# A change to a kernel

A Trainium2 kernel in Tile. Each change is traced through the code before it is run; then its result is given, and at the end why.

## The inputs

From the reference program:

~~~python
D_MODEL = 1024
BATCH = 1
SEQ = 128
DEPTH = 1
DEC_BATCH = 1
DEC_SEQ = 512
PAST_LEN = 256
GRID_W = 64
POS_BASE = 10000.0
EPS = 1e-6
HG_HEADS = 4
HG_DK = 128
HG_DV = 128
HG_WIDTH = HG_HEADS * HG_DV
HG_CHUNK = 16
SG_GROUPS = 4
SG_WIDTH = 512
SG_GROUP_DIM = SG_WIDTH // SG_GROUPS
SG_CHUNK = 128
POOL_WINDOWS = (2, 4, 8, 16)
POOL_WIDTH = 512
POOL_GROUP_DIM = POOL_WIDTH // len(POOL_WINDOWS)
N_BRANCH = 3
IN_COLS = 5 * HG_WIDTH + 2 * SG_WIDTH + POOL_WIDTH + N_BRANCH * D_MODEL
D_FF = 2816
CONV_WIDTH = 3
N_MOD = 6
kernel_name = "hybrid_hgrn2_sgmlp_pool_diffusion_step"
_drawn_inputs = setup_inputs
def setup_inputs(seed: int = 0) -> dict:
    key = jax.random.key(seed)
    ks = jax.random.split(key, 32)
    f32 = jnp.float32
    nrm = lambda k, shape, s: jax.random.normal(k, shape, f32) * s
    D = D_MODEL
    return {
        'x_prompt': nrm(ks[0], (BATCH, SEQ, D), 1.0),
        'x_sample': nrm(ks[1], (DEC_BATCH, DEC_SEQ, D), 1.0),
        'c': nrm(ks[2], (DEC_BATCH, D), 1.0),
        'state_hgrn': nrm(ks[3], (DEC_BATCH, DEPTH, 2, HG_HEADS, HG_DK, HG_DV), 0.5),
        'c_ctx': nrm(ks[4], (D,), 1.0),
        'norm_mix': 1.0 + nrm(ks[5], (DEPTH, D), 0.05),
        'norm_ffn': 1.0 + nrm(ks[6], (DEPTH, D), 0.05),
        'w_ada': nrm(ks[7], (DEPTH, D, N_MOD * D), 0.5 * D ** -0.5),
        'b_ada': nrm(ks[8], (DEPTH, N_MOD * D), 0.02),
        'w_in': nrm(ks[9], (DEPTH, D, IN_COLS), D ** -0.5),
        'lb_logits': nrm(ks[10], (DEPTH, 2, HG_WIDTH), 0.5),
        'hg_norm': 1.0 + nrm(ks[11], (DEPTH, HG_DV), 0.05),
        'w_branch_hg': nrm(ks[12], (DEPTH, HG_WIDTH, D), HG_WIDTH ** -0.5),
        'w_branch_sg': nrm(ks[13], (DEPTH, SG_WIDTH, D), SG_WIDTH ** -0.5),
        'w_branch_pool': nrm(ks[14], (DEPTH, POOL_WIDTH, D), POOL_WIDTH ** -0.5),
        'w_out': nrm(ks[15], (DEPTH, D, D), D ** -0.5),
        'sg_norm': 1.0 + nrm(ks[16], (DEPTH, SG_WIDTH), 0.05),
        'sg_w': nrm(ks[17], (DEPTH, SG_GROUPS, SG_CHUNK, SG_CHUNK), SG_CHUNK ** -0.5),
        'sg_b': 1.0 + nrm(ks[18], (DEPTH, SG_GROUPS, SG_CHUNK), 0.1),
        'pool_w': nrm(ks[19], (DEPTH, len(POOL_WINDOWS), POOL_GROUP_DIM, POOL_GROUP_DIM), POOL_GROUP_DIM ** -0.5),
        'pool_scale': 1.0 + nrm(ks[20], (DEPTH, POOL_WIDTH), 0.1),
        'ffn_up': nrm(ks[21], (DEPTH, D, 2 * D_FF), D ** -0.5),
        'ffn_conv_w': nrm(ks[22], (DEPTH, CONV_WIDTH, 2 * D_FF), CONV_WIDTH ** -0.5),
        'ffn_conv_b': nrm(ks[23], (DEPTH, 2 * D_FF), 0.02),
        'ffn_down': nrm(ks[24], (DEPTH, D_FF, D), D_FF ** -0.5),
        'final_norm': 1.0 + nrm(ks[25], (D,), 0.05),
    }
def setup_inputs(seed=0):
    import zlib
    import numpy as np
    out = dict(_drawn_inputs(seed))
    spreads = {}
    factors = {'state_hgrn': 25.202,
     'norm_ffn': 4.078,
     'hg_norm': 8.0,
     'sg_norm': 8.0,
     'sg_b': 5.271,
     'pool_scale': 4.014,
     'ffn_conv_b': 8.0}
    for name, (base, spread) in spreads.items():
        noise = np.random.default_rng([zlib.crc32(name.encode()), seed]).standard_normal(out[name].shape)
        drawn = base * np.exp(spread * noise) if base else spread * noise
        out[name] = __import__('jax').numpy.asarray(drawn.astype(out[name].dtype))
    for name, factor in factors.items():
        out[name] = (out[name] * factor).astype(out[name].dtype)
    return out
~~~

## The kernel

This version passes the check below. Parts that the changes do not touch are left out, as marked.

~~~python
from contextlib import ExitStack
import numpy as np
import concourse.bass as bass
import concourse.tile as tile
from concourse import mybir
from concourse._compat import with_exitstack
F32 = mybir.dt.float32
F32R = mybir.dt.float32r
I32 = mybir.dt.int32
AF = mybir.ActivationFunctionType
ALU = mybir.AluOpType
PSUM = bass.MemoryType.PSUM
P = 128
D = 1024
KD = D // P
TS, TP = 512, 128
T = TS + TP
NT = T // P
HALF = T // 2
GAP = 4
TF = T + GAP
H = TF // 2
DFF = 2816
NFF = DFF // P
HK = KD // 2
WBUFS = 9
NH = 4
# ... lines 28 to 31 left out
OFF_Q, OFF_FF, OFF_FB, OFF_ZI, OFF_ZG, OFF_ZU, OFF_ZV, OFF_ZP, OFF_GATE = (
# ... lines 33 to 36 left out
for _n, _w in (("c", 16), ("norm_mix", 8), ("norm_ffn", 8), ("hg_norm", 1), ("sg_norm", 4),
# ... lines 38 to 41 left out
def level_view(t, lo, n, m):
    a = t[:]
    return bass.AP(a.tensor, a.offset + lo, [list(a.ap[0]), [2 * m, n // (2 * m)], [m + T, 2], [1, m]])
def sibling_view(t, first, step, x, n, m):
    a = t[:]
    return bass.AP(a.tensor, a.offset + first, [list(a.ap[0]), [2, n // (2 * m)], [step, 2], [0, m]])
@with_exitstack
def block_kernel(ctx: ExitStack, tc, x_prompt, x_sample, state, w_ada, w_in, w_bhg, w_bsg,
                 w_bpool, w_out, ffn_up, ffn_down, final_norm, sg_b, params, sg_wT, pool_w,
# ... lines 51 to 53 left out
    ctx.enter_context(tc.manual_schedule(engines={mybir.EngineType.PE}))
    def pool(stack, name, bufs=1, space=None, side="left"):
        kw = {"side": side}
        if space is not None:
            kw = {"space": space}
        return stack.enter_context(tc.tile_pool(name=name, bufs=bufs, reuse_waits="tile", **kw))
    keep = pool(ctx, "keep")
    small = pool(ctx, "small", bufs=4)
    wpool = pool(ctx, "wpool")
    mpool = pool(ctx, "mpool")
    h1st = ExitStack()
    hpool = pool(h1st, "hpool")
    dram = ctx.enter_context(tc.tile_pool(name="dram", bufs=1, space=bass.MemoryType.DRAM))
# ... lines 67 to 76 stand in the diff
    rowsr = spool.tile([16, 2, 512], F32R, name="rowsr")
    rtabr, rselr = rowsr[:, 0, :], rowsr[:, 1, :].rearrange("p (i t) -> p i t", i=4)
    ctab = spool.tile([P, 512], F32, name="ctab")
    pk = keep.tile([P, NPK], F32, name="pk")
    ident = keep.tile([P, P], F32, name="ident")
    def par(name, i=0, n=1):
        a = PK[name][0] + i
        return pk[:, a:a + n]
    negh, lbe, lbr = (keep.tile([P, 8], F32, name=n) for n in ("negh", "lbe", "lbr"))
    nc.gpsimd.memset(negh[:], -0.5)
    nc.scalar.activation(lbe[:], negh[:], AF.Sigmoid)
    def rsqrt_mean(out, ss, n, eps=EPS):
        nc.gpsimd.tensor_scalar(out, ss, 1.0 / n, eps, op0=ALU.mult, op1=ALU.add)
        nc.gpsimd.tensor_tensor(out, out, negh[:, :ss.shape[-1]], op=ALU.pow)
    def split(hi, lo, src):
        nc.scalar.activation(hi, src, AF.Copy)
        nc.vector.tensor_tensor(lo, src, hi.bitcast(F32), op=ALU.subtract)
    def wraw(parts, nk, pl=None, bufs=4):
        raw = (pl or wpool).tile([P, 1024], F32, tag="raw", name="raw", bufs=bufs)
        n = sum(src.shape[-1] for _, src in parts)
        dst = raw[:, 0:nk * n].rearrange("p (a b) -> p a b", a=nk)
        for c0, src in parts:
            nc.sync.dma_start(dst[:, :, c0:c0 + src.shape[-1]], src)
        return dst
    def wpair(raw):
        nk, n = raw.shape[1:]
        return tuple(wpool.tile([P, 1024], F32R, tag="w", name=name, bufs=WBUFS)[:, 0:nk * n]
                     .rearrange("p (a b) -> p a b", a=nk) for name in ("wh", "wl"))
    def wsplit(raw):
# ... lines 106 to 111 stand in the diff
        return (w, ((n * 512, 512),), 2 * q, 2)
    def unit_parts(u):
        w, spans, k0, nk = u
        at, parts = 0, []
        for c0, n in spans:
# ... lines 117 to 129 stand in the diff
            + [rows_unit(w_out, n, q) for n in range(2) for q in range(4)]
            + [rows_unit(ffn_down, n, q) for n in range(2) for q in range(NFF // 2)])
    planned, fetched = iter(plan), []
    def fetch(n):
        while len(fetched) < n:
            u = next(planned, None)
            if u is None:
                return
            fetched.append((u, wsplit(wraw(unit_parts(u), u[3]))))
    def unit(u, ahead=2):
        fetch(1)
        got, ws = fetched.pop(0)
        assert got[1:] == u[1:] and got[0] is u[0]
        fetch(ahead)
        return ws
    def mm3(out, ws, xs, first, last, more=False):
        (wh, wl), (xh, xl) = ws, xs
        nc.tensor.matmul(out, lhsT=wh, rhs=xh, start=first, stop=False, skip_group_check=more)
        nc.tensor.matmul(out, lhsT=wh, rhs=xl, start=False, stop=False, skip_group_check=more)
        nc.tensor.matmul(out, lhsT=wl, rhs=xh, start=False, stop=last, skip_group_check=more)
    now, due = [0], []
    def later(n, fn):
        at = now[0] + n
        i = sum(d <= at for d, _ in due)
        due.insert(i, (at, fn))
    def tick():
        now[0] += 1
        while due and due[0][0] <= now[0]:
            due.pop(0)[1]()
    def drain():
        while due:
            due.pop(0)[1]()
    def features(ps, ws, xs, spans, nk=KD):
        for i, (a, b) in spans:
            for k in range(nk):
                mm3(ps[:, i, 0:b - a], ws(k) if callable(ws) else tuple(w[:, k, :] for w in ws),
                    tuple(x[:, k, a:b] for x in xs), k == 0, k == nk - 1)
                if k % 2 == 1:
                    tick()
    def tokens(w, n, xs, tile_, done, ahead=True):
        ws = [unit(rows_unit(w, n, q), 0) for q in range(4)]
        for i in range(NT):
            ps = tile_()
            for k in range(KD):
                mm3(ps, tuple(t[:, k, i * P:(i + 1) * P] for t in xs), tuple(w[:, k % 2, :] for w in ws[k // 2]),
                    k == 0, k == KD - 1)
                if k == KD - 1:
                    done(i, ps)
                if k % 2 == 1:
                    if i == NT - 1 and ahead:
                        fetch(min(k // 2 + 1, 3))
                    tick()
# ... lines 182 to 204 left out
    cs = keep.tile([P, KD, 32], F32, name="cs")
    nc.gpsimd.memset(cs[:], 0.0)
    def ada(raw, k0, ps, mixed=True):
        nk, n = raw.shape[1:]
        for k in range(nk):
            w = raw[:, k, :].rearrange("p (a g c) -> p g a c" if mixed else "p (g a c) -> p g a c", g=4, c=32)
            for g in range(4):
                tile_ = slice(32 * g, 32 * g + 32)
                nc.tensor.matmul(ps[tile_, 0:n // 4], lhsT=cs[:, k0 + k, :], rhs=w[:, g], start=(k0 + k == 0),
                                 stop=(k0 + k == KD - 1), tile_position=(0, 32 * g))
    sc1, sh1, sc2, sh2 = (keep.tile([P, KD, 2], F32, name=n) for n in ("sc1", "sh1", "sc2", "sh2"))
# ... lines 216 to 222 left out
    def set_shift(sh, base, j, t):
        n = t.shape[1]
        nc.vector.tensor_tensor(sh[:, j:j + n, :], t, wide(par("b_ada", base * KD + j, n)), op=ALU.add)
    def set_scale(sc, base, gain, j, t):
        n = t.shape[1]
        jj = base * KD + j
        nc.vector.tensor_tensor(sc[:, j:j + n, :], t, wide(b1[:, jj:jj + n]), op=ALU.add)
        nc.vector.tensor_tensor(sc[:, j:j + n, :], sc[:, j:j + n, :], wide(par(gain, j, n)), op=ALU.mult)
    gscr = dram.tile([2, 2, D], F32, name="gscr")
    def load_gate(pl, n):
        g = pl.tile([P, 2, D], F32, tag="gbc", name="gbc", bufs=1)
        a = gscr[:]
        nc.sync.dma_start(g[:], bass.AP(a.tensor, a.offset + n * 2 * D, [[0, P], [D, 2], [1, D]]))
        return g
# ... lines 237 to 254 stand in the diff
        nc.vector.tensor_tensor(xts[i][:, 512:], xts[i][:, 512:], ctab[:], op=ALU.add)
    def factor(i):
        ss = small.tile([P, 1], F32, name="ss")
        nc.scalar.activation(junk[:], xts[i][:], AF.Square, accum_out=ss[:])
        rs[i] = small.tile([P, 1], F32, name="rs")
        rsqrt_mean(rs[i][:], ss[:], D)
    def scaled(i):
        xns[i] = spool.tile([P, D], F32, tag="xn", name="xn", bufs=3)
        nc.vector.tensor_scalar(xns[i][:], xts[i][:], rs[i][:], None, op0=ALU.mult)
    def transpose1(i):
        pts[i] = [psA.tile([P, 4, P], F32, tag="zv", name="pt", bufs=6) for hf in range(2)]
        for k in range(KD):
            nc.tensor.transpose(pts[i][k // 4][:, k % 4, :], xns[i][:, k * P:(k + 1) * P], ident[:])
    def transposed1(i, halves=(0, 1)):
        for hf in halves:
            copy = (nc.scalar.copy, nc.vector.tensor_copy)[hf]
            copy(xnT[:, hf * 4:hf * 4 + 4, i * P:(i + 1) * P], pts[i][hf][:])
    def conditioning():
        csig = keep.tile([P, 16], F32, name="csig")
        nc.scalar.activation(csig[:], par("c", 0, 16), AF.Sigmoid)
        nc.vector.tensor_tensor(cs[:, :, 0:2], par("c", 0, 16).rearrange("p (k v) -> p k v", v=2),
                                csig[:].rearrange("p (k v) -> p k v", v=2), op=ALU.mult)
        nc.vector.tensor_scalar(b1[:], par("b_ada", 0, 48), 1.0, None, op0=ALU.add)
    def mod1():
        for k in range(KD):
            ps = psB.tile([P, 64], F32, tag="ada", name="ps_ada", bufs=2)
            for half in range(2):
                ada(araw.pop(0), 4 * half, ps)
# ... lines 283 to 288 left out
                yield
    mods = mod1()
    with tc.manual_schedule(engines={mybir.EngineType.Activation, mybir.EngineType.DVE, mybir.EngineType.Pool}):
        nc.scalar.activation(rowsr[:], rows_[:], AF.Copy)
        pps = [psA.tile([P, 512], F32, tag="zv", name="pp", bufs=6) for i in range(4)]
# ... lines 294 to 322 left out
        ws = wh, wl
# ... lines 324 to 331 left out
    zv_ps = {i: psA.tile([P, 512], F32, tag="zv", name=f"zv{i}", bufs=6) for i in range(5)}
    for k in range(KD):
        if k % 2 == 0 and k:
            ws = wsplit(wzv[k // 2])
        if k + 3 < KD:
            load_mod(k + 3)
        if k % 2 == 0 and k + 2 < KD:
            load_zv(k // 2 + 1)
        if k == KD - 2:
# ... lines 341 to 343 left out
        for i in range(NT):
            tok = slice(i * P, (i + 1) * P)
            if k:
                mm3(zv_ps[i][:], tuple(x[:, k, tok] for x in hx), tuple(w[:, k % 2, :] for w in ws), False, k == KD - 1)
            elif i == 0:
                for x, w in ((0, 0), (0, 1), (1, 0)):
                    for r in range(NT):
                        nc.tensor.matmul(zv_ps[r][:], lhsT=hx[x][:, k, r * P:(r + 1) * P], rhs=ws[w][:, k % 2, :],
                                         start=(x + w == 0), stop=False)
            if i == 1:
                next(mods, None)
                next(mods, None)
    lb = keep.tile([P, 8], F32, name="lb")
    lb1 = keep.tile([P, 8], F32, name="lb1")
    tc.keep_in_program_order(nc.vector.tensor_tensor(lbe[:], par("lb", 0, 8), par("lb", 0, 8), op=ALU.subtract))
    nc.gpsimd.memset(lbr[:], float(np.e))
    nc.gpsimd.tensor_tensor(lbe[:], lbr[:], lbe[:], op=ALU.pow)
    nc.vector.reciprocal(lbr[:], lbe[:])
    nc.vector.tensor_tensor(lbe[:], lbe[:], lbr[:], op=ALU.mult)
    nc.vector.tensor_tensor(lb[:], lbe[:], lbe[:], op=ALU.subtract)
    nc.vector.tensor_scalar(lb1[:], lb[:], -1.0, 1.0, op0=ALU.mult, op1=ALU.add)
    for i in range(NT):
        nc.scalar.activation(vsg[:, i, :], zv_ps[i][:], AF.Gelu_apprx_tanh)
        ss = small.tile([P, 1], F32, name="ss")
        nc.scalar.activation(junk[:, :512], vsg[:, i, :], AF.Square, accum_out=ss[:])
        rs = small.tile([P, 1], F32, name="rs")
# ... lines 370 to 443 stand in the diff
            s = s2
            m *= 2
# ... lines 446 to 488 stand in the diff
                    elif m == 3:
                        set_shift(sh2, 3, 0, per_feature(ps, KD))
                    else:
                        set_scale(sc2, 4, "norm_ffn", 0, per_feature(ps, KD))
# ... lines 493 to 507 stand in the diff
    oh = (og.tile([P, NH, T], F32R, name="ohgh"), og.tile([P, NH, T], F32R, name="ohgl"))
    hzst = ExitStack()
    hz = pool(hzst, "hz", side="right")
    hst = ExitStack()
    hp = pool(hst, "hp", side="right")
# ... lines 513 to 520 stand in the diff
        q = hz.tile([P, T], F32, tag="q", name="q", bufs=1)
        tot = hz.tile([P, 2, T], F32, tag="tot", name="tot", bufs=2)
        xk = hz.tile([P, 2, T], F32, tag="xk", name="xk", bufs=2)
        gz = hz.tile([P, T], F32, tag="gz", name="gz", bufs=2)
        def sig():
            return hz.tile([P, T], F32, tag="sig", name="sig", bufs=2)
        def forget(ps, d):
            at = slice(d * NH + h, d * NH + h + 1)
            for to, sign, bias in ((tot[:, 1 - d, :], 1.0, lb[:, at]), (xk[:, d, :], -1.0, 0.0)):
                sg = sig()
                nc.scalar.activation(halves(sg[:]), ps[:, :, 0:HALF], AF.Sigmoid, scale=sign)
                nc.scalar.activation(to, sg[:], AF.Identity, scale=lb1[:, at], bias=bias)
        def silu(ps, dst, scale):
            sg = sig()
            nc.scalar.activation(halves(sg[:]), ps[:, :, 0:HALF], AF.Sigmoid)
            nc.vector.scalar_tensor_tensor(halves(dst[:]), ps[:, :, 0:HALF], scale, halves(sg[:]),
                                           op0=ALU.mult, op1=ALU.mult)
        silu(z_cols(OFF_Q + h * P), q, float(P) ** -0.5)
        forget(z_cols(OFF_FF + h * P), 0)
        forget(z_cols(OFF_FB + h * P), 1)
        silu(z_cols(OFF_ZG + h * P), gz, 1.0)
        return q, tot, xk, gz
    def head(h, q, tot, xk, gz):
# ... lines 544 to 549 left out
        nc.vector.tensor_tensor(xq[:], tot[:], q[:].rearrange("p (a t) -> p a t", a=1).to_broadcast([P, 2, T]),
                                op=ALU.mult)
        kd = hp.tile([P, T], F32, tag="kd", name="kd", bufs=2)
        nc.vector.tensor_tensor(kd[:], xk[:, 0, :], xk[:, 1, :], op=ALU.add)
        def scores(ck, rhs):
            px = aux_tile("scores")
            for i in range(NT):
                nc.tensor.matmul(px[:, i, :], lhsT=ck[:, i * P:(i + 1) * P], rhs=rhs(i), start=True, stop=True)
            return px
        at = hp.tile([P, NT, P], F32, tag="at", name="at")
        yield 3
        px = scores(kd, lambda i: q[:, i * P:(i + 1) * P])
# ... lines 562 to 564 left out
        for n, m in enumerate(LEVELS):
# ... lines 566 to 570 left out
            px = scores(ck, lambda i: level_view(xq, i * P, P, m))
# ... lines 572 to 577 left out
            ev, od = (bass.AP(a.tensor, a.offset + o, [list(a.ap[0]), [2, 2 * x]]) for o in (0, 1))
# ... lines 579 to 582 left out
        for d, chunks in enumerate(((0, 1, 2, 4), (1, 2, 3, 4))):
            px = aux_tile("kt")
# ... lines 585 to 619 left out
        nc.vector.tensor_tensor(o[:], po[:, 0:NT, :],
                                rs[:].rearrange("p (i a) -> p i a", a=1).to_broadcast([P, NT, P]), op=ALU.mult)
        yield 6
        pt = aux_tile("ot")
        for i in range(NT):
            nc.tensor.transpose(pt[:, i, :], o[:, i, :], ident[:])
        og_ = hp.tile([P, T], F32, tag="kd", name="og_", bufs=2)
        nc.vector.scalar_tensor_tensor(og_[:].rearrange("p (i t) -> p i t", i=NT), pt[:, 0:NT, :],
                                       par("hg_norm"), gz[:].rearrange("p (i t) -> p i t", i=NT),
                                       op0=ALU.mult, op1=ALU.mult)
        split(oh[0][:, h, :], oh[1][:, h, :], og_[:])
    ready = []
    LEVEL_TICKS = (3, 3, 3, 3, 2, 2, 2)
    def all_heads():
        for h in range(NH):
            while len(ready) <= h:
                yield 1
            yield from head(h, *ready[h])
    steps = all_heads()
    def step():
        n = next(steps, None)
        if n is not None:
            later(n, step)
    step()
    for h in range(NH):
        ready.append(head_inputs(h))
    gates = []
    for tag in ("tot", "xk"):
        g = hz.tile([P, 2, T], F32, tag=tag, name="hgate2", bufs=2)
        gates += [g[:, 0, :], g[:, 1, :]]
    gates += [hz.tile([P, T], F32, tag=tag, name="hgate", bufs=b)[:]
              for tag, b in (("gz", 2), ("sig", 2), ("sig", 2), ("q", 1))]
    mst = ExitStack()
    for n, (what, j) in enumerate(HG_ORDER):
        if n == 6:
            drain()
            hst.close()
# ... lines 657 to 665 stand in the diff
    h1st.close()
    bst = ExitStack()
    bp = pool(bst, "bp")
    hfp = pool(bst, "hfp")
    b12st = ExitStack()
    b12p = pool(b12st, "b12p")
    gst = ExitStack()
    gp = pool(gst, "gp", side="right")
    gate = load_gate(gp, 0)
    x2 = mpool.tile([P, NT, D], F32, tag="m", name="x2")
    nc.sync.dma_start(x2[:, 0:4, :], xscr[:].rearrange("(i p) d -> p i d", p=P))
    nc.sync.dma_start(x2[:, 4, :], x_prompt[0])
    x2scr = dram.tile([P, NT, D], F32, name="x2scr")
    def quarter(pl, name):
        return tuple(pl.tile([P, HK, H], F32R, tag="bf", name=name + part, bufs=6) for part in "hl")
    b11, b21, b22 = (quarter(bp, name) for name in ("b11", "b21", "b22"))
    b12 = tuple(b12p.tile([P, HK, H], F32R, name="b12" + part) for part in "hl")
    h2 = hfp.tile([P, KD, TF], F32, tag="hf", name="h2")
    nc.vector.memset(h2[:, :, TS:TS + GAP], 0.0)
    for t in b12 + b22:
        nc.vector.memset(t[:, :, TS - H:TS - H + GAP].bitcast(F32), 0.0)
    nconv = keep.tile([P, 3 * NFF], F32, name="nconv")
    nc.vector.tensor_scalar(nconv[:], par("conv_w", 3 * NFF, 3 * NFF), -1.0, None, op0=ALU.mult)
    def residual(i, n, ps, t):
        sl = slice(n * 512, (n + 1) * 512)
        nc.vector.tensor_tensor(t, ps, gate[:, i // 4, sl], op=ALU.mult)
        nc.vector.tensor_tensor(x2[:, i, sl], x2[:, i, sl], t, op=ALU.add)
    def at_token(i):
        return i * P + (GAP if i == 4 else 0)
    first_half = keep.tile([P, 2, NT], F32, name="first_half")
    def squares(i, n, sq, r):
# ... lines 697 to 699 left out
        if n == 0:
            nc.gpsimd.tensor_scalar(fh, ss[:], 1.0 / D, EPS, op0=ALU.mult, op1=ALU.add)
# ... lines 702 to 705 left out
    def project(i, n, ps):
        residual(i, n, ps, hz.tile([P, T], F32, tag="gz", name="rt", bufs=2)[:, 0:512])
# ... lines 708 to 724 left out
        if i == 2:
            raws[2, 0] = up_raw(2, 0)
# ... lines 727 to 730 left out
    def transposed(i):
        pt = [up_tile().rearrange("p (k t) -> p k t", k=HK) for hf in range(2)]
        for k in range(KD):
            nc.tensor.transpose(pt[k // HK][:, k % HK, :], xns[i][:, k * P:(k + 1) * P], ident[:])
# ... lines 735 to 737 left out
        for c, op in ((sc2, ALU.mult), (sh2, ALU.add)):
            nc.vector.tensor_tensor(x[:, 0:HK, :], pt[0] if op == ALU.mult else x[:, 0:HK, :],
                                    c[:, 0:HK, vv:vv + 1].to_broadcast([P, HK, P]), op=op)
        for k in range(HK, KD):
            nc.scalar.activation(x[:, k, :], pt[1][:, k - HK, :], AF.Identity, bias=sh2[:, k, vv:vv + 1],
                                 scale=sc2[:, k, vv:vv + 1])
            if k == 5:
                yield
        parts = []
        if t0 < H:
            c = slice(t0, min(t1, H))
            parts += [(b, c, h2[:, k:k + HK, c]) for k, b in ((0, b11), (HK, b21))]
        if t1 > H:
            c = slice(max(t0, H), t1)
            parts += [(b, slice(c.start - H, c.stop - H), h2[:, k:k + HK, c]) for k, b in ((0, b12), (HK, b22))]
        for (hi, lo), c, src in parts:
            nc.scalar.activation(hi[:, :, c], src, AF.Copy)
        yield
        for (hi, lo), c, src in parts:
            nc.vector.tensor_tensor(lo[:, :, c], src, hi[:, :, c].bitcast(F32), op=ALU.subtract)
        yield
    pst = ExitStack()
    ps_f = pool(pst, "ps_f", bufs=8, space=PSUM)
    def up_tile():
        return ps_f.tile([P, 512], F32, tag="up", name="up")[:]
# ... lines 763 to 770 stand in the diff
        nc.vector.tensor_tensor(s, a21, a22, op=ALU.add)
        nc.vector.tensor_tensor(a21, a21, half_of(raws[p, 0], 0), op=ALU.add)
        forms[p, "sum"] = s
    def sums2(p):
        a11, a12 = (half_of(raws[p, 0], n) for n in range(2))
        nc.vector.tensor_tensor(a11, a11, forms[p, "sum"], op=ALU.add)
        nc.vector.tensor_tensor(a12, a12, a11, op=ALU.add)
    def high(p, what, src, room=None):
        room = room or wpair(src)
        if len(src.shape) == 3 and src.shape[1] == HK:
            hi, lo = room[0][:, 0:HK, :], room[0][:, HK:KD, :]
        else:
            hi, lo = room
        nc.scalar.activation(hi, src, AF.Copy)
        forms[p, what] = (hi, lo, src)
    def low(p, what):
        hi, lo, src = forms[p, what]
        nc.vector.tensor_tensor(lo, src, hi.bitcast(F32), op=ALU.subtract)
    def one_form():
        return (wpool.tile([P, 1024], F32R, tag="w", name="ws", bufs=WBUFS)[:].rearrange("p (k c) -> p k c", k=KD),)
    def of(p, what, n=None):
        hi, lo = forms[p, what][0:2]
        return (hi, lo) if n is None else (half_of(hi, n), half_of(lo, n))
    def first_unit(p):
        raws[p, 0] = up_raw(p, 0)
        if p == 0:
            room = tuple(hz.tile([P, 2, T], F32, tag="xk", name="w2", bufs=2)[:].rearrange("p a b -> p (a b)")
                         [:, 0:D].bitcast(F32R).rearrange("p (k c) -> p k c", k=KD) for _ in range(2))
            high(p, "A1", raws[p, 0], room)
            low(p, "A1")
        else:
            hi = one_form()[0]
            nc.scalar.activation(hi, raws[p, 0], AF.Copy)
            los = [hz.tile([P, T], F32, tag="sig", name="w2", bufs=2)[:, 0:512].bitcast(F32R)
                   .rearrange("p (k c) -> p k c", k=HK) for _ in range(2)]
            for n in range(2):
                nc.vector.tensor_tensor(los[n], half_of(raws[p, 0], n), half_of(hi, n).bitcast(F32), op=ALU.subtract)
            forms[p, "A1"] = (hi, los)
    def product(p, what, bank, xs, first=False):
        if what[0:2] == "A1":
            hi, lo = forms[p, "A1"][0:2]
            n = int(what[2])
            ws = (half_of(hi, n), lo[n] if isinstance(lo, list) else half_of(lo, n))
        elif what == "s":
            ws = of(p, "s")
        else:
            ws = of(p, *{"t": ("tu", 0), "u": ("tu", 1), "w": ("wA", 0), "A22": ("wA", 1)}[what])
        for k in range(HK):
            mm3(bank[:, 0:H], tuple(w[:, k, :] for w in ws), tuple(x[:, k, :] for x in xs),
                first and k == 0, k == HK - 1, not first)
# ... lines 821 to 848 left out
    def input_sums(n, a, b):
        x11, x12, x21, x22 = (f[:, :, a:b] for f in (f11, f12, f21, f22))
# ... lines 851 to 866 left out
    q1, q2, t3, q4 = (tuple(tp.tile([P, HK, H], F32R, name=name + part) for part in "hl")
                      for name in ("q1", "q2", "t3", "q4"))
    EARLY = 3
    SEEN = TS + GAP - H
    def plain(s, half, xs):
        bank = up_tile()
# ... lines 873 to 926 left out
    parts = {}
    def down(i, n, k, ws, piece=None):
        t0 = at_token(i)
        for c, ps in pss[i] if piece is None else [pss[i][piece]]:
            mm3(ps, tuple(t[:, t0:t0 + P] for t in parts[n, k]), tuple(w[:, k % 2, c] for w in ws),
                k == 0, k == NFF - 1)
    for p in range(1, NFF + 1):
# ... lines 934 to 970 left out
        if not real:
            pss = [[(slice(0, 512), up_tile())] for i in range(NT)]
            ws = unit(rows_unit(ffn_down, 0, 0), 0)
# ... lines 974 to 1014 left out
    gate = load_gate(lp, 1)
# ... lines 1016 to 1028 left out
        nc.scalar.activation(h0, h0, AF.Copy, scale=rs[:])
# ... lines 1030 to 1034 left out
    for at, (n, k) in enumerate(order):
# ... lines 1036 to 1042 left out
        if k % 2 == 0:
            ws = unit(rows_unit(ffn_down, n, k // 2))
# ... lines 1045 to 1103 left out
def layout(i):
# ... lines 1105 to 1108 left out
    parts = {"c": feat(np.concatenate([i["c"], i["c_ctx"][None]])),
# ... lines 1110 to 1141 left out
~~~

## The check

Each version is built for the chip and then run in the instruction-level simulator with its race detector on. The run must end, and the outputs must be finite and agree with the reference within bounds. A version can fail by a data race, a semaphore race, a deadlock, NaN or inf, wrong values, a read of memory that it has not written, or a refusal by the build. The simulator fills memory that was never written with NaN and refuses most reads of bytes that still belong to an earlier tile. Tile gives a tile its slot at its first write; tiles of one tag take their slots in the order in which the code first writes them, while other ready work may be reordered; a deadlock over slots is found when the kernel is built.

## Change 1, to the kernel above

~~~diff
--- before.py
+++ after.py
@@ -67,10 +67,14 @@
     st = ExitStack()
     zst = ExitStack()
     vp = pool(zst, "vp", side="right")
-    vsg = vp.tile([P, NT, 512], F32, name="vsg")
+    ZA, ZB, ZW = 8, 8 + TS + 16, 8 + TS + 16 + TP + 8
+    def wide_scratch(name):
+        return vp.tile([P, 4 * ZW], F32, tag="vs", name=name, bufs=1)
+    vsg = wide_scratch("vsg")[:, 0:NT * 512].rearrange("p (i c) -> p i c", i=NT)
     spool = pool(st, "spool", side="right")
-    psA = pool(st, "psA", space=PSUM)
-    psB = pool(st, "psB", space=PSUM)
+    psst = ExitStack()
+    psA = pool(psst, "psA", space=PSUM)
+    psB = pool(psst, "psB", space=PSUM)
     xnT = mpool.tile([P, KD, T], F32, tag="m", name="xnT")
     xts = [spool.tile([P, D], F32, name=f"xt{i}") for i in range(NT)]
     rows_ = spool.tile([16, 2, 512], F32, name="rows_")
@@ -106,6 +110,8 @@
         ws = wpair(raw)
         split(*ws, raw)
         return ws
+    def half_of(t, n):
+        return t[:, n * HK:(n + 1) * HK, :]
     def cols_unit(w, c0, nk=KD):
         return (w, ((c0, P),), 0, nk)
     def rows_unit(w, n, q):
@@ -117,13 +123,9 @@
             parts.append((at, w[k0 * P:(k0 + nk) * P, c0:c0 + n].rearrange("(k p) c -> p k c", p=P)))
             at += n
         return parts
-    def branch_units(gcol, w_b):
-        return [u for j in range(KD) for u in (cols_unit(w_in, gcol + j * P), cols_unit(w_b, j * P, NH))]
     HG_ORDER = ([("g", j) for j in range(6)]
                 + [("b", 0), ("b", 1), ("b", 2), ("g", 6), ("b", 3), ("b", 4), ("b", 5), ("g", 7), ("b", 6), ("b", 7)])
-    plan = ([cols_unit(w_in, c + g * P) for c in (OFF_ZU, OFF_ZP) for g in range(NH)]
-            + branch_units(OFF_GATE + D, w_bsg) + branch_units(OFF_GATE + 2 * D, w_bpool)
-            + [rows_unit(w_in, OFF_ZI // 512, q) for q in range(4)]
+    plan = ([rows_unit(w_in, OFF_ZI // 512, q) for q in range(4)]
             + [cols_unit(w_in, c + h * P) for h in range(NH) for c in (OFF_Q, OFF_FF, OFF_FB, OFF_ZG)]
             + [cols_unit(w_in, OFF_GATE + j * P) if what == "g" else cols_unit(w_bhg, j * P, NH)
                for what, j in HG_ORDER]
@@ -237,18 +239,20 @@
     xscr = dram.tile([TS, D], F32, name="xscr")
     ZS = ((0, (0, HALF)), (1, (HALF, T)))
     hx = (hpool.tile([P, KD, T], F32R, name="h1h"), hpool.tile([P, KD, T], F32R, name="h1l"))
+    qscr = dram.tile([P, 2, HK, HALF], F32, name="qscr")
+    vscr = dram.tile([P, NT, 512], F32, name="vscr")
     junk = spool.tile([P, D], F32, name="junk")
     def modulate1(k, between=lambda: None):
-        full = spool.tile([P, T], F32, tag="full", name="full", bufs=2)
+        full = xnT[:, k, :]
         if k == 0:
             nc.vector.tensor_scalar(full[:, 0:TS], xnT[:, k, 0:TS], sc1[:, k, 0:1], sh1[:, k, 0:1],
                                     op0=ALU.mult, op1=ALU.add)
         for v, a, b in ((0, 0, TS), (1, TS, T))[k == 0:]:
             nc.scalar.activation(full[:, a:b], xnT[:, k, a:b], AF.Identity,
                                  bias=sh1[:, k, v:v + 1], scale=sc1[:, k, v:v + 1])
-        nc.scalar.activation(hx[0][:, k, :], full[:], AF.Copy)
+        nc.scalar.activation(hx[0][:, k, :], full, AF.Copy)
         between()
-        nc.vector.tensor_tensor(hx[1][:, k, :], full[:], hx[0][:, k, :].bitcast(F32), op=ALU.subtract)
+        nc.vector.tensor_tensor(hx[1][:, k, :], full, hx[0][:, k, :].bitcast(F32), op=ALU.subtract)
     rs, xns, pts = {}, {}, {}
     def positions(i):
         nc.vector.tensor_tensor(xts[i][:, 0:512], xts[i][:, 0:512], pps[i][:], op=ALU.add)
@@ -370,74 +374,166 @@
         rsqrt_mean(rs[:], ss[:], 512)
         nc.vector.tensor_scalar(vsg[:, i, :], vsg[:, i, :], rs[:], None, op0=ALU.mult)
     st.close()
-    pst = ExitStack()
-    ps_aux = pool(pst, "ps_aux", bufs=2, space=PSUM)
-    ps_mm = pool(pst, "ps_mm", bufs=2, space=PSUM)
-    def mm_tile(name="mm"):
-        return ps_mm.tile([P, 2, 512], F32, tag="mm", name=name)
-    def aux_tile(name="aux"):
-        return ps_aux.tile([P, 8, P], F32, tag="aux", name=name)
-    merged = mpool.tile([P, KD, T], F32, tag="m", name="merged")
+    zk = pool(zst, "zk", side="right")
+    def store_v(i, ps):
+        vt = zk.tile([P, T], F32, tag="u", name="v", bufs=4)[:, 0:512]
+        nc.scalar.activation(vt, ps, AF.Copy)
+        nc.sync.dma_start(vscr[:, i, :], vt)
+    tokens(w_in, OFF_ZI // 512, hx, lambda: psA.tile([P, 512], F32, tag="zv", name="zi", bufs=6)[:], store_v, False)
+    psst.close()
+    zps = ExitStack()
+    ps_px = pool(zps, "ps_px", bufs=1, space=PSUM)
+    ps_q = pool(zps, "ps_q", bufs=5, space=PSUM)
+    def px_tile(name="px"):
+        return ps_px.tile([P, 2, 512], F32, tag="px", name=name)
+    def q_tile():
+        return ps_q.tile([P, 512], F32, tag="q", name="q")[:, 0:HALF]
     def halves(ap):
         return ap.rearrange("p (h c) -> p h c", h=2)
-    zk = pool(zst, "zk", side="right")
-    sgw = zk.tile([P, NH, P], F32, name="sgw")
+    x11, x12, x21, x22 = (xnT[:, a:a + HK, c:c + HALF] for a in (0, HK) for c in (0, HALF))
+    zq1, zq2, zt3 = (tuple(zk.tile([P, HK, HALF], F32R, name=name + part) for part in "hl")
+                     for name in ("zq1", "zq2", "zt3"))
+    zq4 = tuple(x[:, 0:HK, HALF:] for x in hx)
+    for n in range(2):
+        nc.sync.dma_start(qscr[:, n], zq4[n].bitcast(F32))
+    nc.vector.tensor_tensor(x11, x11, x12, op=ALU.subtract)
+    split(zq1[0][:], zq1[1][:], x11)
+    nc.vector.tensor_tensor(x12, x22, x12, op=ALU.subtract)
+    nc.vector.scalar_tensor_tensor(x22, x11, -1.0, x22, op0=ALU.mult, op1=ALU.subtract)
+    split(zq2[0][:], zq2[1][:], x22)
+    split(zt3[0][:], zt3[1][:], x12)
+    nc.vector.scalar_tensor_tensor(x21, x21, -1.0, x22, op0=ALU.mult, op1=ALU.subtract)
+    split(*zq4, x21)
+    z11, z21, z22 = (tuple(x[:, a:a + HK, c:c + HALF] for x in hx) for a, c in ((0, 0), (HK, 0), (HK, HALF)))
+    merged = mpool.tile([P, KD, T], F32, tag="m", name="merged")
+    sgw = zk.tile([P, NH, P], F32, tag="sgw", name="sgw", bufs=1)
     nc.sync.dma_start(sgw[:], sg_wT)
     sgb = zk.tile([P, NH, P], F32, name="sgb")
     nc.sync.dma_start(sgb[:], sg_b)
-    pw = zk.tile([P, NH, P], F32, name="pw")
-    nc.sync.dma_start(pw[:], pool_w)
     edge = zk.tile([P, 4, 2, 8], F32, name="edge")
     nc.sync.dma_start(edge[:], edge_c)
     gb = zk.tile([P, 2, 256], F32, name="gb")
     nc.sync.dma_start(gb[:], gate_b)
     def branch_operand(pl, name):
-        return (pl.tile([P, NH, T], F32R, tag="oh", name=name + "h"),
-                pl.tile([P, NH, T], F32R, tag="ol", name=name + "l"))
-    osg = (zk.tile([P, NH, T], F32R, name="osgh"), zk.tile([P, NH, T], F32R, name="osgl"))
-    opl = (zk.tile([P, NH, T], F32R, name="oplh"), zk.tile([P, NH, T], F32R, name="opll"))
-    def z_cols(c0):
-        ws = unit(cols_unit(w_in, c0))
-        ps = mm_tile()
-        features(ps, ws, hx, ZS)
-        return ps
+        return (pl.tile([P, NH, T], F32R, tag="oh", name=name + "h", bufs=1),
+                pl.tile([P, NH, T], F32R, tag="ol", name=name + "l", bufs=1))
+    osg = branch_operand(zk, "osg")
+    zpairs = iter([OFF_ZU, OFF_ZU + 2 * P] + [OFF_GATE + D + j * P for j in range(0, KD, 2)]
+                  + [OFF_ZP, OFF_ZP + 2 * P] + [OFF_GATE + 2 * D + j * P for j in range(0, KD, 2)])
+    def pair_forms():
+        c0 = next(zpairs, None)
+        if c0 is None:
+            yield None
+        raws = [wraw(unit_parts(cols_unit(w_in, c)), KD) for c in (c0, c0 + P)]
+        a11, a12, a21, a22 = (half_of(r, n) for r in raws for n in range(2))
+        sm = zk.tile([P, HK * P], F32, tag="s", name="s", bufs=1)[:].rearrange("p (k c) -> p k c", k=HK)
+        nc.vector.tensor_tensor(sm, a21, a22, op=ALU.add)
+        nc.vector.tensor_tensor(a21, a21, a11, op=ALU.add)
+        f = {}
+        def put(ws, *names):
+            for n, name in enumerate(names):
+                f[name] = tuple(half_of(w, n) for w in ws)
+        put(wsplit(raws[0]), "A11", "A12")
+        nc.vector.tensor_tensor(a11, a11, sm, op=ALU.add)
+        nc.vector.tensor_tensor(a12, a12, a11, op=ALU.add)
+        ws = wpool.tile([P, 1024], F32R, tag="w", name="ws", bufs=WBUFS)[:].rearrange("p (k c) -> p k c", k=KD)
+        f["s"] = half_of(ws, 0), half_of(ws, 1)
+        split(*f["s"], sm)
+        put(wsplit(raws[0]), "t", "u")
+        yield f
+        put(wsplit(raws[1]), "w", "A22")
+        yield f
+    pending = []
+    def z_pair(done, extra=()):
+        f = made.pop()
+        extra = list(extra) + [lambda: None] * 2
+        def product(bank, what, xs, first=False):
+            for k in range(HK):
+                mm3(bank, tuple(w[:, k, :] for w in f[what]), tuple(x[:, k, :] for x in xs),
+                    first and k == 0, k == HK - 1, not first)
+                if k % 2 == 1:
+                    tick()
+        a, b = q_tile(), q_tile()
+        product(a, "A11", z11, True)
+        product(b, "A12", z21, True)
+        while pending:
+            pending.pop(0)()
+        g0, g1 = (zk.tile([P, T], F32, tag="u", name="z", bufs=4) for _ in range(2))
+        ev = zk.tile([P, 3 * HALF], F32, tag="ev", name="ev", bufs=2)[:].rearrange("p (n t) -> p n t", n=3)
+        nc.scalar.activation(ev[:, 0, :], a, AF.Copy)
+        c = q_tile()
+        product(c, "s", zq1, True)
+        forms = pair_forms()
+        nc.scalar.activation(ev[:, 1, :], c, AF.Copy)
+        nc.vector.tensor_tensor(g0[:, 0:HALF], b, ev[:, 0, :], op=ALU.add)
+        product(a, "t", zq2)
+        nc.scalar.activation(ev[:, 2, :], a, AF.Copy)
+        following = next(forms)
+        extra[0]()
+        product(c, "u", z22)
+        if following:
+            next(forms)
+            made.append(following)
+        nc.vector.tensor_tensor(g0[:, HALF:], c, ev[:, 2, :], op=ALU.add)
+        done(0, g0)
+        product(a, "w", zt3)
+        nc.vector.tensor_tensor(g1[:, HALF:], a, ev[:, 1, :], op=ALU.add)
+        extra[1]()
+        def rest():
+            product(a, "A22", zq4)
+            done(1, g1, a)
+        pending.append(rest)
+    def activated(func):
+        def done(n, g, a=None):
+            if n == 0:
+                nc.scalar.activation(g[:], g[:], func)
+            else:
+                nc.scalar.activation(g[:, HALF:], g[:, HALF:], func, scale=-1.0)
+                nc.scalar.activation(g[:, 0:HALF], a, func, scale=-1.0)
+        return done
     def spatial(g, u):
-        px = aux_tile()
+        px = px_tile()[:].rearrange("p a (b c) -> p (a b) c", c=P)
         for i in range(NT):
             nc.tensor.matmul(px[:, i, :], lhsT=vsg[:, i, g * P:(g + 1) * P], rhs=sgw[:, g, :], start=True, stop=True)
-        mix = zk.tile([P, NT, P], F32, tag="mix", name="mix", bufs=2)
+        mix = zk.tile([P, 3 * HALF], F32, tag="ev", name="mix", bufs=2)[:, 0:T].rearrange("p (a b) -> p a b", a=NT)
         bias = sgb[:, g:g + 1, :].to_broadcast([P, NT, P])
-        nc.vector.scalar_tensor_tensor(mix[:], px[:, 0:NT, :], par("sg_norm", g), bias, op0=ALU.mult, op1=ALU.add)
-        mixf = mix[:].rearrange("p a b -> p (a b)")
+        nc.vector.scalar_tensor_tensor(mix, px[:, 0:NT, :], par("sg_norm", g), bias, op0=ALU.mult, op1=ALU.add)
+        mixf = mix.rearrange("p a b -> p (a b)")
         nc.vector.tensor_tensor(mixf, mixf, u[:], op=ALU.mult)
         split(osg[0][:, g, :], osg[1][:, g, :], mixf)
-    for g in range(NH):
-        ps = z_cols(OFF_ZU + g * P)
-        u = zk.tile([P, T], F32, tag="u", name="u", bufs=4)
-        nc.scalar.activation(halves(u[:]), ps[:, :, 0:HALF], AF.Gelu_apprx_tanh)
-        later(14, lambda g=g, u=u: spatial(g, u))
+    forms = pair_forms()
+    made = [next(forms)]
+    next(forms)
+    gelu = activated(AF.Gelu_apprx_tanh)
+    for g0 in (0, 2):
+        def gelu_done(n, u, a=None, g0=g0):
+            gelu(n, u, a)
+            later(6, lambda: spatial(g0 + n, u))
+        z_pair(gelu_done)
     def pool_out(g, pooled):
-        px = ps_aux.tile([P, 2, 512], F32, tag="aux", name="px")
+        px = px_tile()
         for h, (a, b) in ZS:
             nc.tensor.matmul(px[:, h, 0:HALF], lhsT=pw[:, g, :], rhs=pooled[:, a:b], start=True, stop=True)
         nc.scalar.activation(halves(opl[0][:, g, :]), px[:, :, 0:HALF], AF.Copy, scale=par("pool_scale", g))
         nc.vector.scalar_tensor_tensor(halves(opl[1][:, g, :]), px[:, :, 0:HALF], par("pool_scale", g),
                                        halves(opl[0][:, g, :].bitcast(F32)), op0=ALU.mult, op1=ALU.subtract)
-    ZA, ZB, ZW = 8, 8 + TS + 16, 8 + TS + 16 + TP + 8
-    for g in range(NH):
-        ps = z_cols(OFF_ZP + g * P)
+    scratch_ = []
+    def pooling(g, z):
         w = WINDOWS[g]
-        zp = zk.tile([P, ZW], F32, tag="zp", name="zp", bufs=2)
+        if not scratch_:
+            a = wide_scratch("pooling")
+            scratch_.extend(a[:, n * ZW:(n + 1) * ZW] for n in range(4))
+        zp, *ws = scratch_[g % 2], scratch_[2], scratch_[3]
         for a, b in ((0, ZA), (ZA + TS, ZB), (ZB + TP, ZW)):
             nc.vector.memset(zp[:, a:b], 0.0)
-        nc.scalar.activation(zp[:, ZA:ZA + HALF], ps[:, 0, 0:HALF], AF.Copy)
-        nc.scalar.activation(zp[:, ZA + HALF:ZA + TS], ps[:, 1, 0:TS - HALF], AF.Copy)
-        nc.scalar.activation(zp[:, ZB:ZB + TP], ps[:, 1, TS - HALF:HALF], AF.Copy)
+        for sign, src, a, b in z:
+            nc.scalar.activation(zp[:, a + ZA:b + ZA] if b <= TS else zp[:, a + ZB - TS:b + ZB - TS], src, AF.Copy,
+                                 scale=sign)
         s = zp
         lo, hi = 0, ZW
         m = 1
         while m < w:
-            s2 = zk.tile([P, ZW], F32, tag="ws", name="ws", bufs=2)
+            s2 = ws[m.bit_length() % 2]
             a, b = (1, 0) if m == 1 else (m // 2, m // 2)
             lo, hi = lo + a, hi - b
             nc.vector.tensor_tensor(s2[:, lo:hi], s[:, lo - a:hi - a], s[:, lo + b:hi + b], op=ALU.add)
@@ -446,43 +542,32 @@
         e = w // 2
         for r, c0 in ((0, ZA), (1, ZA + TS - e)):
             step = ZB - ZA if r == 0 else ZB + TP - ZA - TS
-            a = s[:]
+            a = s
             view = bass.AP(a.tensor, a.offset + c0, [list(a.ap[0]), [step, 2], [1, e]])
             nc.vector.tensor_tensor(view, view, edge[:, g:g + 1, r, 0:e].to_broadcast([P, 2, e]), op=ALU.mult)
         pooled = zk.tile([P, T], F32, tag="u", name="pooled", bufs=4)
         for z0, a, b in ((ZA, 0, TS), (ZB, TS, T)):
             nc.vector.scalar_tensor_tensor(pooled[:, a:b], s[:, z0:z0 + b - a], 1.0 / w, zp[:, z0:z0 + b - a],
                                            op0=ALU.mult, op1=ALU.subtract)
-        later(8, lambda g=g, pooled=pooled: pool_out(g, pooled))
-    def gate_cols(j, gcol, g):
-        ps = z_cols(gcol + j * P)
-        nc.scalar.activation(halves(g), ps[:, :, 0:HALF], AF.Sigmoid)
-    def branch_cols(j, w_b, o, g, first=False):
-        ps = mm_tile()
-        features(ps, unit(cols_unit(w_b, j * P, NH)), o, ZS, NH)
-        if first:
-            nc.vector.tensor_tensor(halves(merged[:, j, :]), ps[:, :, 0:HALF], halves(g), op=ALU.mult)
-        else:
-            nc.vector.tensor_tensor(halves(g), ps[:, :, 0:HALF], halves(g), op=ALU.mult)
-            nc.vector.tensor_tensor(merged[:, j, :], merged[:, j, :], g, op=ALU.add)
+        later(8, lambda: pool_out(g, pooled))
     ada_plan = [(m, k) for m in (2, 5, 3, 4) for k in range(KD)]
     ada_raws = []
     def fetch_ada(n):
         while ada_plan and len(ada_raws) < n:
             m, k = ada_plan.pop(0)
-            ada_raws.append(wraw(unit_parts((w_ada, ((m * D, D),), k, 1)), 1, zk, 3))
+            ada_raws.append(wraw(unit_parts((w_ada, ((m * D, D),), k, 1)), 1, zk, 2))
     def ada_gate(n, ps):
-        g = zk.tile([P, 256], F32, tag="g", name="g", bufs=1)
-        nc.vector.tensor_tensor(g[:], ps, gb[:, n, :], op=ALU.add)
+        g = zk.tile([P, HK * P], F32, tag="s", name="g", bufs=1)[:, 0:256]
+        nc.vector.tensor_tensor(g, ps, gb[:, n, :], op=ALU.add)
         for q in range(4):
             nc.sync.dma_start(gscr[n, :, q * 256:(q + 1) * 256], g[32 * q:32 * q + 2, :])
     def ada_rest():
         for m in (2, 5, 3, 4):
-            ps = aux_tile()[:, 0:2, :].rearrange("p a b -> p (a b)")
+            ps = ps_px.tile([P, 256], F32, tag="ada", name="ada")[:]
             for k in range(KD):
                 fetch_ada(1)
                 ada(ada_raws.pop(0), k, ps, m in (3, 4))
-                fetch_ada(3)
+                fetch_ada(2)
                 if k == KD - 1:
                     if m in (2, 5):
                         ada_gate(m // 3, ps)
@@ -493,15 +578,53 @@
                 if k % 2 == 1:
                     yield
     rest = ada_rest()
-    def branch(gcol, w_b, o, first):
-        for j in range(KD):
-            g = zk.tile([P, T], F32, tag="u", name="gate", bufs=4)
-            gate_cols(j, gcol, g[:])
+    def products(j, w_b, o, gates, first):
+        raw = wraw(unit_parts((w_b, ((j * P, 2 * P),), 0, NH)), NH)
+        both = tuple(zk.tile([P, NH, 2 * P], F32R, tag="wb", name="wb", bufs=2)[:] for _ in range(2))
+        split(*both, raw)
+        def columns(n):
             next(rest)
-            branch_cols(j, w_b, o, g[:], first)
-    branch(OFF_GATE + D, w_bsg, osg, True)
-    branch(OFF_GATE + 2 * D, w_bpool, opl, False)
+            ps = px_tile()
+            features(ps, tuple(x[:, :, n * P:(n + 1) * P] for x in both), o, ZS, NH)
+            g, m = gates[n], merged[:, j + n, :]
+            nc.vector.tensor_tensor(halves(m if first else g[:]), ps[:, :, 0:HALF], halves(g[:]), op=ALU.mult)
+            if not first:
+                nc.vector.tensor_tensor(m, m, g[:], op=ALU.add)
+        return [lambda n=n: columns(n) for n in range(2)]
+    sigmoid = activated(AF.Sigmoid)
+    def gate_pair(extra):
+        gates = []
+        def done(n, g, a=None):
+            gates.append(g)
+            sigmoid(n, g, a)
+        z_pair(done, extra)
+        return gates
+    extra = ()
+    for j in range(0, KD, 2):
+        gates = gate_pair(extra)
+        extra = products(j, w_bsg, osg, gates, True)
+    for g0 in (0, 2):
+        def pool_done(n, g, a=None, g0=g0):
+            parts = [(-1.0, a, 0, HALF)] if n else [(1.0, g[:, 0:HALF], 0, HALF)]
+            parts += [((1.0, -1.0)[n], g[:, x:y], x, y) for x, y in ((HALF, TS), (TS, T))]
+            pooling(g0 + n, parts)
+        z_pair(pool_done, extra)
+        if extra:
+            extra = ()
+            opl = branch_operand(zk, "opl")
+            pw = zk.tile([P, NH, P], F32, tag="sgw", name="pw", bufs=1)
+            nc.sync.dma_start(pw[:], pool_w)
+    for j in range(0, KD, 2):
+        gates = gate_pair(extra)
+        extra = products(j, w_bpool, opl, gates, False)
+    while pending:
+        pending.pop(0)()
+    for n in range(2):
+        nc.sync.dma_start(zq4[n].bitcast(F32), qscr[:, n])
+    for f in extra:
+        f()
     drain()
+    zps.close()
     zst.close()
     ogst = ExitStack()
     og = pool(ogst, "og")
@@ -513,8 +636,19 @@
     masks = hp.tile([P, len(LEVELS), P], I32, name="masks")
     nc.sync.dma_start(masks[:], masks_c)
     v = hp.tile([P, NT, 512], F32, name="v")
-    tokens(w_in, OFF_ZI // 512, hx, lambda: mm_tile()[:, 0, :],
-           lambda i, ps: nc.scalar.activation(v[:, i, :], ps, AF.Copy))
+    nc.sync.dma_start(v[:], vscr[:])
+    pst = ExitStack()
+    ps_aux = pool(pst, "ps_aux", bufs=2, space=PSUM)
+    ps_mm = pool(pst, "ps_mm", bufs=2, space=PSUM)
+    def mm_tile(name="mm"):
+        return ps_mm.tile([P, 2, 512], F32, tag="mm", name=name)
+    def aux_tile(name="aux"):
+        return ps_aux.tile([P, 8, P], F32, tag="aux", name=name)
+    def z_cols(c0):
+        ws = unit(cols_unit(w_in, c0))
+        ps = mm_tile()
+        features(ps, ws, hx, ZS)
+        return ps
     def flat(t):
         return t[:].rearrange("p a b -> p (a b)")
     def head_inputs(h):
@@ -657,9 +791,13 @@
             mg = pool(mst, "mg", side="right")
             mx = (mg.tile([P, KD, T], F32R, name="mh"), mg.tile([P, KD, T], F32R, name="ml"))
         if what == "g":
-            gate_cols(j, OFF_GATE, gates[j])
+            ps = z_cols(OFF_GATE + j * P)
+            nc.scalar.activation(halves(gates[j]), ps[:, :, 0:HALF], AF.Sigmoid)
         else:
-            branch_cols(j, w_bhg, oh, gates[j])
+            ps, g = mm_tile(), gates[j]
+            features(ps, unit(cols_unit(w_bhg, j * P, NH)), oh, ZS, NH)
+            nc.vector.tensor_tensor(halves(g), ps[:, :, 0:HALF], halves(g), op=ALU.mult)
+            nc.vector.tensor_tensor(merged[:, j, :], merged[:, j, :], g, op=ALU.add)
             split(mx[0][:, j, :], mx[1][:, j, :], merged[:, j, :])
     pst.close()
     ogst.close()
@@ -763,8 +901,6 @@
     raws, forms, banks, us, evs, accs = {}, {}, {}, {}, {}, {}
     def up_raw(p, s):
         return wraw(unit_parts(cols_unit(ffn_up, (p + s * NFF) * P)), KD)
-    def half_of(t, n):
-        return t[:, n * HK:(n + 1) * HK, :]
     def sums(p):
         s = hz.tile([P, T], F32, tag="q", name="s", bufs=1)[:, 0:512].rearrange("p (k c) -> p k c", k=HK)
         a21, a22 = (half_of(raws[p, 1], n) for n in range(2))
~~~

### Trace

1. Hunks in order.
 - `vsg` becomes a view of `wide_scratch` (tag `vs`, one slot, 4*672 floats). PSUM pools move to `psst`.
 - `half_of` moves up. `plan` drops ZU, ZP and both branches and starts with the four ZI row units.
 - `modulate1` works in place in `xnT`. DRAM `qscr` and `vscr` are new.
 - The ZI `tokens` call moves ahead, on `psA`, storing to `vscr`. New PSUM pools are `ps_px` and `ps_q`. The seven-product form adds `zq1`, `zq2`, `zt3`, and `zq4` over part of `hx`. `z_pair`, `pair_forms` and `pooling` are new.
 - Tags shrink: ada `raw` 3 to 2, and `g` shares `s`.
 - `products` and `gate_pair` replace `branch`; `hx` is restored; `v` loads from `vscr`; the `g`/`b` loop is inlined.

2. In-place modulation. At k = 0, DVE does 0:512 and ACT does `[k == 0:]`, that is 512:640. For other k, ACT does both spans. Input and output are the same elements, so `xnT` holds the modulated values once `hx` is made. `xnT` is read again only by the sums, before `merged` (same tag `m`) is first written in `columns`. Closed.

3. Does the algebra hold? X11..X22 are k-half by token-half.
 - `x11` = X11-X12; `x12` = X22-X12, taken before `x22` changes; `x22` = -(X11-X12)-X22; `x21` = -X21-`x22` = X11+X22-X12-X21.
 - Weights: `sm` = A21+A22; `a21` = A11+A21; A11 and A12 are split before `a11` changes; t = A11+A21+A22; u = t+A12; w = A11+A21.
 - `b + ev0` = A12X21+A11X11 = C11.
 - Bank a after t: A11X12-A11X22+(A21+A22)(X12-X11-X22). Bank c after u: (A21+A22)(X11-X12)+(A11+A12+A21+A22)X22. Their sum is A11X12+A12X22 = C12.
 - Bank a after w: -A21X11+A22(X12-X11-X22). Adding `ev1` leaves -A21X12-A22X22 = -C22.
 - Bank a after A22 times `zq4`: -A21X11-A22X21 = -C21.

 Both halves of g1 are negated. `activated` uses `scale=-1.0` on both, and `pool_done` uses -1.0 for all three parts when n = 1. Closed.

4. `zq4` overwrites `hx[:, 0:4, 320:]`. Of `hx`, products read only z11, z21, z22 and `zq4`, never X12. The old bytes go to `qscr` first. ZI `tokens` reads the whole `hx` earlier. The last `rest` is popped before `nc.sync.dma_start(zq4[n].bitcast(F32), qscr[:, n])`, and `z_cols` comes after it. Tile tracks the DRAM tile's write before its read. Both sides are F32 [P,4,320], so no cast occurs on the sync queue. The matmul reads them as F32R; the bytes were rounded when saved, and the gap columns of `b12` are likewise zeroed through an F32 bitcast. Whether the builder treats a DMA there as it treats a memset is unprinted.

5. PSUM. `psA` 6 + `psB` 2 = 8 banks. Then `px` 2, `ada` 1, `q` 5 = 8. Then `aux` 4 and `mm` 4 after `zps.close()`. A `q` output is 320 columns in its own bank. The first product starts with `start=True` at k = 0; the later ones accumulate with the group check skipped, on bits still set (the Trainium skill's PSUM page: a matmul without `first_mm` adds where the bit is set, and engine reads and writes do not change the bits). The ada bank is held across calls but is not shared.

6. `q` slots. A pair uses a, b, c; the next pair's a, b take slots 4 and 5; `rest` then frees a, and b was free already, so c finds room. No cycle.

7. `w` slots, 9. A pair takes A(2), s(1), tu(2), wA(2) = 7. `next(forms)` runs after product t: live are tu 2 and wA 2, and the new A, s, tu take 5, total 9. A and s were already consumed earlier on PE. After product u, the new wA' takes the old tu pair: 2+7 = 9. Exact, no cycle. The ZI row units use 8 and `ahead=False` leaves none behind. The `raw` tag needs two for a pair plus one for `products`, of four.

8. `u` slots, 4. Each product gives 2 ticks.
 - Gelu: `spatial` of n = 0 is due 6 ticks on, at the end of the next A12; that of n = 1 is due at the end of the next u. Live never exceeds 4.
 - Gate pairs: two old gates and two new; the old ones die in `extra[0]` and `extra[1]` of the same call.
 - First pool pair: `extra[0]` has freed one gate before `pooling(0)` writes `pooled`; live are gate1, pooled, then g1 = 3. `pool_out(0)` is due 8 ticks later, w 2 + A11/A12 4 + `rest` 2, before `done(1)`. Closed.
 - `ev`, 2 slots: `mix` overlaps at most the one current `ev`.

9. Names and reused tags. Is `opl` bound when `pool_out(0)` runs? That happens inside the second pool `z_pair`; `opl` and `pw` are made just after the first. `osg`'s last readers, both `columns`, ran within the first. `sgw`'s last read, `spatial(3)`, was in the first gate pair, and so was that of `vsg`, before `wide_scratch("pooling")`. `pool_out(3)` is due at the end of w in the first pool-gate pair, and `columns` first reads `opl` in the following pair.

10. Pooling scratch. `ws[m.bit_length() % 2]` gives m = 1→1, 2→0, 4→1, 8→0, so source and target alternate. `zp` is a third buffer. Writes cover 8:520 and 536:664 plus zeroed gaps 0:8, 520:536, 664:672, so all 672 are written. The view uses `a.offset + c0`, and `s` is a slice whose offset carries n*ZW. The shrinking `lo`/`hi` is as before. Closed.

11. Counts. `zpairs` holds 2+4+2+4 = 12; `z_pair` is called 12 times, and the thirteenth `next` yields None, guarded by `if following`. `rest` yields 4 per m, 16 in all; `columns` runs 4*2*2 = 16 times, and work at k = 7 precedes its yield. `sm` and `g` share tag `s`, but `sm` is read by its split before `pair_forms` yields. The `unit` assertion is met: ZI rows, then head columns, then `HG_ORDER`.

12. SBUF at the `zk` stage. Left: wpool 53248, mpool 20480, hpool 40960 = 114688, plus `keep` and `small`. Right before: vsg 10240 + zk 88832 = 99072. After: 10752, plus u 10240, zq/zt 30720, sgw/sgb/gb 6144, edge 256, operands 20480, s 2048, ev 7680, raw 8192, wb 8192 = 104704. Growth is 5632. The total is 219392 plus keep. The old total, 213760, already exceeds 212992 (208 KiB) and builds, so the limit here is above that; against 229376 (224 KiB) about 9984 bytes remain for keep and small. The printed keep tiles come to roughly 4 KiB. It fits if that is the limit.

13. Pool nesting. Right side: vp, spool closed by `st`, then zk, both closed by `zst`. PSUM stacks close before the next opens. `v` is loaded from `vscr`, written for all five i.

14. No fault found. The riskiest access is the overlay of `zq4` on `hx`, closed by the `qscr` reload after `pending` is emptied. Residual risk is SBUF space and a builder rule on F32R producers. The forecast is a pass.

Verdict before the run: it passes the check (chance of passing: 80 in 100).

### Result

The version passed the check. It also gave the right result on a Trainium2 chip.

## Why change 1 passed

A near version deadlocked:

~~~text
DeadlockException: Deadlock detected!
Tile x2_5811 (needed by I-5812, InstDMACopy from kernel.py::808) is waiting for a slot of tag 'm' of pool 'mpool' (bufs=1); all of that tag's slots are held by merged_1021.
Tile raw_2401 (needed by I-2402, InstDMACopy from kernel.py::103) is waiting for a slot of tag 'raw' (without tag= or offset=, a tile's tag is its name) of pool 'wpool' (bufs=4); all of that tag's slots are held by raw_2192, raw_2267, raw_2273, raw_2399.
If the tiles on a line above must be live at the same time, raise bufs= for their tag or give some of them another tag.
  line 1268, in kernel: with tile.TileContext(nc) as tc:
~~~

From that version to this one:

~~~diff
--- before.py
+++ after.py
@@ -240,4 +240,5 @@
     ZS = ((0, (0, HALF)), (1, (HALF, T)))
     hx = (hpool.tile([P, KD, T], F32R, name="h1h"), hpool.tile([P, KD, T], F32R, name="h1l"))
+    qscr = dram.tile([P, 2, HK, HALF], F32, name="qscr")
     vscr = dram.tile([P, NT, 512], F32, name="vscr")
     junk = spool.tile([P, D], F32, name="junk")
@@ -391,6 +392,9 @@
         return ap.rearrange("p (h c) -> p h c", h=2)
     x11, x12, x21, x22 = (xnT[:, a:a + HK, c:c + HALF] for a in (0, HK) for c in (0, HALF))
-    zq1, zq2, zt3, zq4 = (tuple(zk.tile([P, HK, HALF], F32R, name=name + part) for part in "hl")
-                          for name in ("zq1", "zq2", "zt3", "zq4"))
+    zq1, zq2, zt3 = (tuple(zk.tile([P, HK, HALF], F32R, name=name + part) for part in "hl")
+                     for name in ("zq1", "zq2", "zt3"))
+    zq4 = tuple(x[:, 0:HK, HALF:] for x in hx)
+    for n in range(2):
+        nc.sync.dma_start(qscr[:, n], zq4[n].bitcast(F32))
     nc.vector.tensor_tensor(x11, x11, x12, op=ALU.subtract)
     split(zq1[0][:], zq1[1][:], x11)
@@ -400,5 +404,5 @@
     split(zt3[0][:], zt3[1][:], x12)
     nc.vector.scalar_tensor_tensor(x21, x21, -1.0, x22, op0=ALU.mult, op1=ALU.subtract)
-    split(zq4[0][:], zq4[1][:], x21)
+    split(*zq4, x21)
     z11, z21, z22 = (tuple(x[:, a:a + HK, c:c + HALF] for x in hx) for a, c in ((0, 0), (HK, 0), (HK, HALF)))
     merged = mpool.tile([P, KD, T], F32, tag="m", name="merged")
@@ -552,5 +556,5 @@
         while ada_plan and len(ada_raws) < n:
             m, k = ada_plan.pop(0)
-            ada_raws.append(wraw(unit_parts((w_ada, ((m * D, D),), k, 1)), 1))
+            ada_raws.append(wraw(unit_parts((w_ada, ((m * D, D),), k, 1)), 1, zk, 2))
     def ada_gate(n, ps):
         g = zk.tile([P, HK * P], F32, tag="s", name="g", bufs=1)[:, 0:256]
@@ -564,5 +568,5 @@
                 fetch_ada(1)
                 ada(ada_raws.pop(0), k, ps, m in (3, 4))
-                fetch_ada(3)
+                fetch_ada(2)
                 if k == KD - 1:
                     if m in (2, 5):
@@ -616,4 +620,6 @@
     while pending:
         pending.pop(0)()
+    for n in range(2):
+        nc.sync.dma_start(zq4[n].bitcast(F32), qscr[:, n])
     for f in extra:
         f()
~~~

The place that deadlocked is the `raw` tag of `wpool`, `bufs=4`, from the second pool pair on. In the near version the ada weights used that tag too, and `fetch_ada(3)` left three tiles prefetched when `rest` yielded. The second pool `z_pair` gets `extra = ()`, and so does the first `gate_pair` after it, so no `columns` call reaches `next(rest)` there to consume them. `pair_forms` needs two raw tiles at once, because `sm` comes from the second and is added into the first. Three plus two exceeds four. The PE order is manual, so the ada matmuls stay behind the products that need those forms.

The message lists four holders and `raw_2401` waiting. Likely `raw_2192`, `raw_2267` and `raw_2273` are ada tiles, `raw_2399` the pair's first and `raw_2401` its second. `x2_5811` waiting on `merged_1021` is likely a consequence, since the later reads of `merged` are never reached.

Here `wraw(..., 1, zk, 2)` gives ada its own two slots, and `fetch_ada(2)` refills only after `ada(ada_raws.pop(0), ...)` has issued the matmuls of the popped tile. A held ada tile therefore no longer takes a pair's slot. The deciding rule, slots of one tag against tiles live together, comes from the message and the code.

The trace in hindsight. Step 7 decides the contested tag: two raw tiles for a pair and one for `products`, of four. It never tests ada's two slots in `zk` against `fetch_ada(2)`, nor the stretch with empty `extra`, so the central risk is only partly closed.

Step 8 is false where it says `pool_out(0)` is due after "w 2 + A11/A12 4 + `rest` 2". In the first pool pair `extra[1]()` also ticks 4 times: w 2 + `columns` 4 + A11 2 = 8. It fires at the end of the next A11, still after `opl` is bound.

Step 12's limit and its keep size of "roughly 4 KiB" rested on left-out lines, step 4's F32R doubt on unseen builder behaviour. The pass settles that both build.

To carry over. When prefetched tiles share a tag with a pipeline, count the tiles still held across the stretches in which their consumer is not called, and add the tiles that the next pipeline stage needs at the same time.
